# A change to a kernel

A Trainium2 kernel in raw Bass. Each change is traced through the code before it is run; then its result is given, and at the end why.

## The inputs

From the reference program:

~~~python
D_MODEL = 1024
BATCH = 1
SEQ = 256
DEPTH = 1
CHUNK = 64
Q_BLOCK = 128
HEAD_DIM = 64
N_HEADS_A = 8
N_HEADS_B = 8
N_IDX_HEADS = 8
IDX_DIM = 64
MAX_SELECTED_KEYS = 256
ROT_DIM = HEAD_DIM // 4
ROPE_THETA = 500000.0
N_EXPERTS = 32
TOP_K = 4
D_EXPERT = D_MODEL
SWIGLU_LIMIT = 7.0
SWIGLU_ALPHA = 1.702
EXPERT_BLOCK = 256
RMS_EPS = 1e-6
PROJ_WIDTHS = (N_HEADS_A * HEAD_DIM, HEAD_DIM, HEAD_DIM, N_IDX_HEADS * IDX_DIM, IDX_DIM, N_IDX_HEADS, N_HEADS_B * HEAD_DIM, N_HEADS_B * HEAD_DIM, N_HEADS_B * HEAD_DIM, D_MODEL, D_MODEL)
D_PROJ = sum(PROJ_WIDTHS)
kernel_name = 'hybrid_dsa_stickbreak_moe_block'
_drawn_inputs = setup_inputs
def setup_inputs(seed: int = 0) -> dict:
    key = jax.random.key(seed)
    ks = jax.random.split(key, 16)
    def normal(k, shape, scale):
        return jax.random.normal(k, shape, jnp.float32) * scale
    L = DEPTH
    wa = N_HEADS_A * HEAD_DIM
    wb = N_HEADS_B * HEAD_DIM
    return {
        'x': normal(ks[0], (BATCH, SEQ, D_MODEL), 1.0),
        'norm_mix_g': 1.0 + normal(ks[1], (L, D_MODEL), 0.02),
        'w_in': normal(ks[2], (L, D_MODEL, D_PROJ), D_MODEL ** -0.5),
        'q_norm_g': 1.0 + normal(ks[3], (L, HEAD_DIM), 0.02),
        'k_norm_g': 1.0 + normal(ks[4], (L, HEAD_DIM), 0.02),
        'w_proj_a': normal(ks[5], (L, wa, D_MODEL), wa ** -0.5),
        'w_proj_b': normal(ks[6], (L, wb, D_MODEL), wb ** -0.5),
        'w_out': normal(ks[7], (L, D_MODEL, D_MODEL), D_MODEL ** -0.5),
        'norm_ffn_g': 1.0 + normal(ks[8], (L, D_MODEL), 0.02),
        'w_router': normal(ks[9], (L, D_MODEL, N_EXPERTS), D_MODEL ** -0.5),
        'b_router': normal(ks[10], (L, N_EXPERTS), 0.01),
        'w_gate_up': normal(ks[11], (L, N_EXPERTS, D_MODEL, 2 * D_EXPERT), D_MODEL ** -0.5),
        'b_gate_up': normal(ks[12], (L, N_EXPERTS, 2 * D_EXPERT), 0.01),
        'w_down': normal(ks[13], (L, N_EXPERTS, D_EXPERT, D_MODEL), D_EXPERT ** -0.5),
        'b_down': normal(ks[14], (L, N_EXPERTS, D_MODEL), 0.01),
    }
def setup_inputs(seed=0):
    import zlib
    import numpy as np
    out = dict(_drawn_inputs(seed))
    spreads = {}
    factors = {'q_norm_g': 7.078, 'k_norm_g': 5.212, 'b_gate_up': 8.0, 'b_down': 8.0}
    for name, (base, spread) in spreads.items():
        noise = np.random.default_rng([zlib.crc32(name.encode()), seed]).standard_normal(out[name].shape)
        drawn = base * np.exp(spread * noise) if base else spread * noise
        out[name] = jnp.asarray(drawn.astype(out[name].dtype))
    for name, factor in factors.items():
        out[name] = (out[name] * factor).astype(out[name].dtype)
    return out
~~~

## The kernel

This version passes the check below. Parts that the changes do not touch are left out, as marked.

~~~python
from contextlib import ExitStack
import numpy as np
import concourse.bass as bass
from concourse import mybir
F32 = mybir.dt.float32
BF16 = mybir.dt.bfloat16
I32 = mybir.dt.int32
U32 = mybir.dt.uint32
ALU = mybir.AluOpType
ACT = mybir.ActivationFunctionType
AX_X = mybir.AxisListType.X
P = 128
D = 1024
KC = D // P
SEQ = 256
TB = SEQ // P
HD = 64
NH = 8
NP2 = NH // 2
SEL = 64
CHUNK = 64
ROT = 16
RH = ROT // 2
THETA = 500000.0
NE = 32
TOPK = 4
SLOTS = 64
GU, DN = 4, 2
TURNS = GU + DN
# ... lines 30 to 36 stand in the diff
EPS = 1e-6
LIMIT = 7.0
ALPHA = 1.702
NEG = -1e30
TAKEN = -3e38
NEVER = 3e38
HSCALE = HD ** -0.5
QA, KA, VA, QI, KI, WI = 0, 512, 576, 640, 1152, 1216
QB, KB, VB, GA, GB = 1224, 1736, 2248, 2760, 3784
NTM = 1224
C_ID, C_SLOT, C_ADM, C_CAUSAL, C_OFF, C_EYE = 0, 128, 256, 768, 1152, 1156
C_KEPT = 1188
# ... lines 49 to 51 left out
def shape_constants():
# ... lines 53 to 71 left out
    for b in range(TB):
        rows = slice(b * P, (b + 1) * P)
        c[:, C_COS + b * ROT:C_COS + (b + 1) * ROT] = np.concatenate([cos[rows], cos[rows]], 1)
        c[:, C_SINN + b * RH:C_SINN + (b + 1) * RH] = -sin[rows]
        c[:, C_SIN + b * RH:C_SIN + (b + 1) * RH] = sin[rows]
# ... lines 77 to 81 left out
UNIT_AT = [KC * sum(n for part in UNIT_COLS[:u] for _, n in part) for u in range(len(UNIT_COLS) + 1)]
GAINS = 5 * KC
XT_PARTS = ((0, 1), (1, 1), (2, 3), (5, 3))
def by_partition(w):
    return w.reshape(-1, P, w.shape[-1]).transpose(1, 0, 2)
def laid_out(inputs):
    w_in, w_out = inputs["w_in"][0], inputs["w_out"][0]
    g_mix, g_ffn = inputs["norm_mix_g"][0], inputs["norm_ffn_g"][0]
    pieces = [np.concatenate([w_in[:, a:a + n] for a, n in part], 1) for part in UNIT_COLS]
    gains = [g_mix.reshape(KC, P).T, g_ffn.reshape(KC, P).T,
             g_ffn.reshape(2, P, 4).transpose(1, 0, 2).reshape(P, KC),
             g_ffn.reshape(4, P, 2).transpose(1, 0, 2).reshape(P, KC), g_ffn.reshape(P, KC)]
    head_rows = np.concatenate([inputs["q_norm_g"][0], inputs["k_norm_g"][0], inputs["b_router"][0]])
    return {
        "x": inputs["x"],
        "xt": inputs["x"][0].T.reshape(KC, P, SEQ).transpose(1, 0, 2).reshape(P, KC * SEQ),
        "w_in": np.concatenate([by_partition(w).reshape(P, -1) for w in pieces], 1),
        "gains": np.concatenate(gains, 1),
        "head_rows": np.broadcast_to(head_rows, (P, head_rows.size)),
        "w_proj_a": inputs["w_proj_a"], "w_proj_b": inputs["w_proj_b"],
# ... lines 102 to 112 stand in the diff
        def sem(name):
            return ctx.enter_context(nc.semaphore(name))
        gate_up_room = sb("gate_up_room", [P, 16 * 2048])
        unit = gate_up_room[:, 0:8192].rearrange("p (a n) -> p a n", a=2)
        ring = gate_up_room[:, 8192:]
        cst = sb("cst", [P, C_KEPT])
        X = sb("X", [P, TB, D])
        odd_down = sb("odd_down", [P, 10240])
        even_down = sb("even_down", [P, 8192])
        gate_rest, norm_pair = odd_down[:, 0:6144], odd_down[:, 6144:10240]
        att_pair = even_down[:, 4096:8192]
        XR = norm_pair[:, 0:2048].rearrange("p (b n) -> p b n", b=TB)
# ... lines 125 to 171 left out
        sg, ysb = gflat[:, 1024:1536], gflat[:, 1536:2048]
        hT = hTf.rearrange("p (c r s) -> p c r s", c=4, r=2)
        ofl = cst[:, C_ADM:C_OFF]
        GT = ofl[:, 0:256]
# ... lines 176 to 183 left out
        gm_last, GT_last = xg, sg[:, 0:SEQ]
        hT_last = gm_last.rearrange("p (c r s) -> p c r s", c=4, r=2)
# ... lines 186 to 190 left out
        before, every = tab[:, 0, :], tab[:, 1, :]
# ... lines 192 to 206 left out
        Pp = ctx.enter_context(nc.psum_tensor("Pp", [P, 2, 512], F32))
        Ap = ctx.enter_context(nc.psum_tensor("Ap", [P, 4, 512], F32))
        Bp = ctx.enter_context(nc.psum_tensor("Bp", [P, 2, 512], F32))
        Gps, Ups, Yps, Tps = Pp[:, 0, :], Pp[:, 1, :], Bp[:, 0, :], Bp[:, 1, :]
        Rps = Bp[:, 0, 0:3 * NE].rearrange("p (z e) -> p z e", z=3)
        in_c, in_id, in_v, in_b, in_r = (sem(n) for n in ("in_c", "in_id", "in_v", "in_b", "in_r"))
        d_gb, s_zero, in_bd = sem("d_gb"), sem("s_zero"), sem("in_bd")
        in_x = [sem(f"in_x{b}") for b in range(TB)]
        unit_in = [sem(f"unit_in{u}") for u in range(14)]
        first_in = [sem(f"first_in{i}") for i in range(5)]
        in_xt = [sem(f"in_xt{i}") for i in range(len(XT_PARTS))]
        one_ok, v_dg, m_rb, m_first, v_sx = (sem(n) for n in ("one_ok", "v_dg", "m_rb", "m_first", "v_sx"))
        place_full = [sem(f"place_full{i}") for i in range(PLACES)]
        gu_used, dn_used = sem("gu_used"), sem("dn_used")
        v_chain = sem("v_chain")
        a_chain = sem("a_chain")
        g_chain = sem("g_chain")
        bias_ok, a_bsp, v_bsp = sem("bias_ok"), sem("a_bsp"), sem("v_bsp")
        in_g, p_half, v_gn = sem("in_g"), sem("p_half"), sem("v_gn")
        a_sq, v_ms, p_rt, v_xr = sem("a_sq"), sem("v_ms"), sem("p_rt"), sem("v_xr")
        g_tab, g_wr, v_hs = sem("g_tab"), sem("g_wr"), sem("v_hs")
        m_xt, a_xt, v_xt = sem("m_xt"), sem("a_xt"), sem("v_xt")
        m_half, a_half = sem("m_half"), sem("a_half")
        v_roti, v_rota = sem("v_roti"), sem("v_rota")
        m_ti, v_ti, m_ta, v_ta = sem("m_ti"), sem("v_ti"), sem("m_ta"), sem("v_ta")
        m_sc, a_relu, v_sum = sem("m_sc"), sem("a_relu"), sem("v_sum")
        m_lg, v_lg, a_ex, v_pr = sem("m_lg"), sem("v_lg"), sem("a_ex"), sem("v_pr")
        m_pt, v_pt, m_pv, v_pv = sem("m_pt"), sem("v_pt"), sem("m_pv"), sem("v_pv")
        m_bz, a_bl, v_bs = sem("m_bz"), sem("a_bl"), sem("v_bs")
        m_bc, v_ba, a_bp, m_bv, a_bo = sem("m_bc"), sem("v_ba"), sem("a_bp"), sem("m_bv"), sem("a_bo")
        a_sig, m_mg, v_mg, m_wo = sem("a_sig"), sem("m_mg"), sem("v_mg"), sem("m_wo")
        m_lr, v_tk, a_ge, v_as, m_rk, v_rk = (sem(n) for n in ("m_lr", "v_tk", "a_ge", "v_as", "m_rk", "v_rk"))
        m_g, a_g, v_gp = sem("m_g"), sem("a_g"), sem("v_gp")
        last_quarter = sem("last_quarter")
        last_half = [sem(f"last_half{i}") for i in range(2 * DN)]
        m_g0, d_x0, gu_first = sem("m_g0"), sem("d_x0"), sem("gu_first")
        d_oh, m_ga, d_xt, m_gu = sem("d_oh"), sem("m_ga"), sem("d_xt"), sem("m_gu")
        a_xg, m_tx = sem("a_xg"), sem("m_tx")
        d_gm, a_sg, d_act, m_ht, d_ht = sem("d_gm"), sem("a_sg"), sem("d_act"), sem("m_ht"), sem("d_ht")
# ... lines 246 to 251 stand in the diff
        def uview(u, n=512):
            flat = slot(2, 0, 4096) if u == 2 else unit[:, u % 2, :]
            return flat[:, 0:8 * n].rearrange("p (k n) -> p k n", k=8)
        def urows(u):
            flat = unit[:, 0, :] if u == 10 else slot(4, 0, 4096)
            return flat.rearrange("p (k n) -> p k n", k=4)
        def out_cols(hf):
            return slot(2 * hf, 0, 4096).rearrange("p (k n) -> p k n", k=KC)
        def unit_cols(u):
            return w_in[:, UNIT_AT[u]:UNIT_AT[u + 1]].rearrange("p (k n) -> p k n", k=KC)
        def out_src(hf):
            return w_out[:, 4096 * hf:4096 * hf + 4096].rearrange("p (k n) -> p k n", k=KC)
        units = [(uview(u, 200 if u == 1 else 512), unit_cols(u)) for u in range(10)]
        units += [(urows(10), rows(w_proj_a, 0)), (urows(11), rows(w_proj_b, 0)),
                  (out_cols(0), out_src(0)), (out_cols(1), out_src(1))]
        def gu_rows(e, d):
            return w_gate_up[0, e, d * 4 * P:(d + 1) * 4 * P, :].rearrange("(p h) n -> p (h n)", h=4)
        def whole_rows(e):
            return w_gate_up[0, e].rearrange("(p h) n -> p (h n)", h=KC)
        def gu_src(e, i):
            return gu_rows(e, i // 2)[:, (i % 2) * 4096:(i % 2 + 1) * 4096]
        def first_src(i):
            return w_gate_up[0, 0, i * 2 * P:(i + 1) * 2 * P, :].rearrange("(p h) n -> p (h n)", h=2)
        def dn_src(e, s):
            return w_down[0, e, s * 4 * P:(s + 1) * 4 * P, :].rearrange("(p h) n -> p (h n)", h=4)
        def dn_rows(e):
            return w_down[0, e].rearrange("(p h) n -> p (h n)", h=8)
# ... lines 279 to 285 left out
        def place(e, i):
            if i >= GU:
                return downs[e % 2][:, (i - GU) * 4096:(i - GU + 1) * 4096]
            return quads[e % 2 * 2 + i // 2][:, (i % 2) * 4096:(i % 2 + 1) * 4096]
        def full(e, i):
            return place_full[e % 2 * TURNS + i]
        def signals(e, i):
            if i < GU and e in JOINED:
                return 1 if i == 0 else 0
            if e in (WHOLE if i < GU else EIGHT):
                return 1 - i % 2
            return 2 if (e, i) in ((0, 5), (1, 4), (1, 5), (2, 0)) else 1
        def full_count(e, i):
            return 16 * sum(signals(n, i) for n in range(e % 2, e + 1, 2))
        def by_rows(e):
            return e != 0 and e != BREAK
        def row_gathers(e):
            return sum(by_rows(i) for i in range(e + 1))
        def features(t, k):
            return t[:, (k // 4) * 512:(k // 4 + 1) * 512].rearrange("p (j h) -> p h j", h=4)[:, k % 4, :]
        def first_features(t, k):
            return t[:, (k // 2) * 256:(k // 2 + 1) * 256].rearrange("p (j h) -> p h j", h=2)[:, k % 2, :]
        def first_tokens(r):
            return (Tps[:, 0:256], Yps[:, 256:512])[r].rearrange("p (c s) -> p c s", c=4)
        def at_slots(k):
            return ((k % 4) * 2 + k // 4) * SLOTS
        block = ctx.enter_context(nc.Block())
        @block.sync
        def _(sp):
            def load_first(i, k, n):
                dst, src = units[0]
                sp.dma_start(dst[:, k:k + n, :], src[:, k:k + n, :]).then_inc(first_in[i], 16)
            def load_unit(u):
                dst, src = units[u]
                sp.dma_start(dst, src).then_inc(unit_in[u], 16)
            load_first(0, 0, 1)
            load_first(1, 1, 1)
            load_first(2, 2, 2)
            for b in range(TB):
                sp.dma_start(X[:, b, :], x[0, b * P:(b + 1) * P, :]).then_inc(in_x[b], 16)
# ... lines 326 to 331 stand in the diff
                    return whole_rows(e)[:, i * 4096:(i + 1) * 4096]
                return gu_src(e, i) if e else first_src(i)
            def load(e, i, done=None):
                sp.dma_start(place(e, i), source(e, i)).then_inc(done or full(e, i), 16)
            def load_half(e, i, h, done=None):
                part = slice(2048 * h, 2048 * h + 2048)
                sp.dma_start(place(e, i)[:, part], source(e, i)[:, part]).then_inc(done or full(e, i), 16)
            def load_quad(e, d):
                sp.dma_start(quads[e % 2 * 2 + d], gu_rows(e, d)).then_inc(full(e, 2 * d), 16)
            for u in range(11):
                if u >= 3:
                    sp.wait_ge(m_half, 4 if u == 3 else 2 if u == 4 else 2 * (u - 1))
                if u:
                    load_unit(u)
                if u == 1:
                    sp.dma_start(cst[:, P:], consts[:, P:C_KEPT]).then_inc(in_c, 16)
                    sp.dma_start(cst_once, consts[:, C_KEPT:]).then_inc(in_c, 16)
                if u == 2:
                    sp.wait_ge(m_rb, 1)
                    for s in range(3):
                        sp.dma_start(BG[32 * s:32 * s + 32, :], b_gate_up[0]).then_inc(in_b, 16)
                if u == 3:
                    sp.dma_start(wide_router[:, 0:KC * NE], w_router).then_inc(in_r, 16)
# ... lines 355 to 359 left out
            def released(e, i):
                if i < GU - 1:
                    sp.wait_ge(gu_used, (e - 2) * (GU - 1) + i + 1)
                elif i == GU - 1:
                    sp.wait_ge(m_gu, e - 1)
                elif i < TURNS - 1:
                    sp.wait_ge(dn_used, (e - 2) * (DN - 1) + i - GU + 1)
                else:
                    sp.wait_ge(m_y, e - 1)
            def load_gate_up(e):
                if e in JOINED:
                    released(e, GU - 1)
# ... lines 372 to 387 left out
            def load_down(e):
                if e in EIGHT:
                    released(e, TURNS - 1)
                    sp.dma_start(downs[e % 2], dn_rows(e)).then_inc(full(e, GU), 16)
                    return
                for i in range(GU, TURNS):
# ... lines 394 to 423 left out
            with sp.If(most > SLOTS):
                for i in range(TURNS):
                    sp.wait_ge(full(BREAK, i), full_count(BREAK, i))
                with sp.Fori(0, NE) as e:
                    sp.wait_ge(o_pe, e * (6 * OB) + 1)
                    for i in range(GU):
                        sp.dma_start(place(BREAK, i), whole_rows(e)[:, i * 4096:(i + 1) * 4096]).then_inc(o_full, 16)
                    for s in range(DN):
                        sp.dma_start(place(BREAK, GU + s), dn_rows(e)[:, s * 4096:(s + 1) * 4096]).then_inc(o_full, 16)
                sp.wait_ge(o_pe, NE * 6 * OB + 1)
                for i in range(TURNS):
                    load(BREAK, i, o_full)
            for e in range(BREAK + 2, NE - 2):
                load_gate_up(e)
                load_down(e)
            for e in (NE - 2, NE - 1):
                load_gate_up(e)
            for e in (NE - 2, NE - 1):
                for i in range(GU, TURNS):
                    released(e, i)
                    load_half(e, i, 0, last_half[(e - NE + 2) * DN + i - GU])
                    if (e, i) == (NE - 1, TURNS - 1):
                        for q, done in ((2, last_quarter), (3, full(e, i))):
                            part = slice(1024 * q, 1024 * q + 1024)
# ... lines 448 to 456 stand in the diff
            nc.gpsimd.memset(every_one, 1.0).then_inc(one_ok, 1)
            nc.gpsimd.memset(mhalf[:, :], -0.5).then_inc(p_half, 1)
            nc.gpsimd.memset(ONEB[:, :], 1.0).then_inc(bias_ok, 1)
            nc.gpsimd.memset(wide_router[:, KC * NE:], 0.0)
            def inverse_root(n, count, c):
                pool.wait_ge(v_ms, count)
                nc.gpsimd.tensor_tensor(sm[:, 40 + c:40 + c + n], sm[:, 20 + c:20 + c + n], mhalf[:, 0:n], ALU.pow)\
                    .then_inc(p_rt, 1)
            pool.wait_ge(p_half, 1)
            inverse_root(1, 1, 0)
            inverse_root(1, 2, 1)
            inverse_root(18, 3, 0)
# ... lines 469 to 479 left out
        def _(pe):
            mm, tr = nc.tensor.matmul, nc.tensor.transpose
# ... lines 482 to 490 left out
            def token_half(u, b, n):
# ... lines 492 to 494 left out
                for k in range(KC):
                    if u == 1 and b == 0:
                        pe.wait_ge(v_sx, k + 1)
                    last = mm(bank[:, 0:n], XT[:, k, b * P:(b + 1) * P], uview(u, n)[:, k, :],
                              start=k == 0, stop=k == KC - 1)
                close_half(last)
            def column_half(u, hf):
# ... lines 502 to 504 left out
                for t in range(2):
                    for k in range(KC):
                        c = (2 * hf + t) * P
                        last = mm(bank[:, t * SEQ:(t + 1) * SEQ], uview(u)[:, k, c:c + P], XT[:, k, :],
# ... lines 509 to 511 left out
            for _ in range(8):
                mm(Bp[:, 1, 0:P], every_one, every_one, start=True, stop=True, skip_group_check=True)
            def root_rows():
                pe.wait_ge(v_dg, 1)
                for b in range(TB):
                    last = mm(Bp[:, 0, b * P:(b + 1) * P], every_one, root_diag[:, b, :], start=True, stop=True,
                              skip_group_check=True)
                last.then_inc(m_rb, 1)
            def first_unit():
                for k in range(KC):
# ... lines 522 to 524 left out
                    for b in range(TB):
                        last = mm(Pp[:, b, :], XT[:, k, b * P:(b + 1) * P], uview(0)[:, k, :],
# ... lines 527 to 538 left out
            def query_key_transposes(q0, kbank):
                for b in range(TB):
                    for j in range(NP2):
                        tr(Ap[:, q0 + j // 2, (j % 2) * SEQ + b * P:(j % 2) * SEQ + (b + 1) * P],
# ... lines 543 to 546 left out
            query_key_transposes(0, Ap[:, 2, :]).then_inc(m_ti, 1)
            def head_products(qT, kT, b, base, nk):
                for j in range(NP2):
                    for r in range(2):
                        h = slice(64 * r, 64 * r + 64)
                        if nk == SEQ:
                            dst = Ap[:, 2 * r + j // 2, (j % 2) * SEQ:(j % 2 + 1) * SEQ]
                        else:
                            dst = Ap[:, base + r, j * P:(j + 1) * P]
                        last = mm(dst, qT[h, j, b * P:(b + 1) * P], kT[h, 0:nk], start=True, stop=True)
                return last
            def b_logits(p):
                if p >= 1:
                    pe.wait_ge(a_bo, p)
                for r in range(2):
                    h = slice(64 * r, 64 * r + 64)
                    mm(Bp[:, r, 0:SEQ], KBT[h, p, 0:P], QBT[h, p, :], start=True, stop=False, skip_group_check=True)
                for r in range(2):
                    h = slice(64 * r, 64 * r + 64)
                    last = mm(Bp[:, r, SEQ:384], KBT[h, p, P:SEQ], QBT[h, p, P:SEQ], start=False, stop=False,
                              skip_group_check=True)
                last.then_inc(m_bz, 1)
            def b_sums(p):
                pe.wait_ge(v_bs, p + 1)
                for r in range(2):
                    mm(Bp[:, r, 0:384], lneg, SPt[:, r, :], start=False, stop=False, skip_group_check=True)
                    last = mm(Bp[:, r, P:SEQ], oneg, SPt[:, r, SEQ:384], start=False, stop=True,
                              skip_group_check=True)
                last.then_inc(m_bc, 1)
            def b_values(p):
                pe.wait_ge(a_bp, p + 1)
                for r in range(2):
                    c = slice((2 * p + r) * HD, (2 * p + r + 1) * HD)
                    mm(Bp[64 * r:64 * r + 64, 0, 0:SEQ], VBt[:, 0, c], ET[:, r, 0:SEQ], start=True, stop=False,
                       skip_group_check=True)
                for r in range(2):
                    c = slice((2 * p + r) * HD, (2 * p + r + 1) * HD)
                    last = mm(Bp[64 * r:64 * r + 64, 0, P:SEQ], VBt[:, 1, c], ET[:, r, SEQ:384], start=False,
                              stop=True, skip_group_check=True)
                last.then_inc(m_bv, 1)
            def turn_probabilities(b, count):
# ... lines 588 to 591 left out
                for r in range(2):
                    for kb in range(b + 1):
                        for j in range(NP2):
                            c = (r * NP2 + j) * nk + kb * P
                            last = tr(Ap[:, r * (b + 1) + kb, j * P:(j + 1) * P], W1[:, c:c + P], ident)
                last.then_inc(m_pt, 1)
            def a_values(b, bank, count):
                pe.wait_ge(v_pt, count)
                for kb in range(b + 1):
                    for r in range(2):
                        c = (r * (b + 1) + kb) * 512
                        last = mm(Ap[64 * r:64 * r + 64, bank, :], TM[:, kb, VA:VA + HD], W2[:, c:c + 512],
                                  start=kb == 0, stop=kb == b, skip_group_check=True)
# ... lines 605 to 649 left out
            for c in range(KC):
# ... lines 651 to 654 left out
                for ab, (u, o) in enumerate(((10, OAT), (11, OBT))):
                    pe.wait_ge(unit_in[u], 16)
                    for j in range(NP2):
                        last = mm(Pp[:, c % 2, ab * SEQ:(ab + 1) * SEQ], urows(u)[:, j, c * P:(c + 1) * P],
                                  o[:, j, :], start=j == 0, stop=j == NP2 - 1)
                last.then_inc(m_mg, 1)
            def out_projection(b, hf, c0=0, c1=KC):
                for c in range(c0, c1):
# ... lines 663 to 666 left out
                    last = mm(Ap[:, 2 * b + hf, :], XT[:, c, b * P:(b + 1) * P], out_cols(hf)[:, c, :],
                              start=c == 0, stop=c == KC - 1)
                if c1 == KC:
                    last.then_inc(m_wo, 1)
            def turn_h(b, i):
                pe.wait_ge(v_hs, 2 * b + i + 1)
                bank = Bp[:, i, :] if b == 0 else Ap[:, i, :]
                for k in range(4 * i, 4 * i + 4):
                    last = tr(bank[:, (k % 4) * P:(k % 4 + 1) * P], X[:, b, k * P:(k + 1) * P], ident)
                last.then_inc(m_xt, 1)
            def router_products(b, i):
                pe.wait_ge(a_xt, 1 + 2 * b + i)
                for k in range(4 * i, 4 * i + 4):
                    last = mm(Pp[:, 0, b * P:(b + 1) * P], XT[:, k, b * P:(b + 1) * P],
                              wide_router[:, k * NE:k * NE + P],
                              start=k == 0, stop=k == KC - 1, skip_group_check=True)
# ... lines 683 to 697 left out
            mm(Rps[:, 0, :], before, AS[:, 0, :], start=True, stop=True, skip_group_check=True).then_inc(m_rk, 1)
            router_products(1, 0)
            turn_h(1, 1)
            def gather_first(b, r):
                for k in range(4 * r, 4 * r + 4):
                    last = mm(first_tokens(r)[:, k % 4, :], first_features(X[:, b, :], k), OH[:, b, :],
                              start=b == 0 and k == 0, stop=b == 1, skip_group_check=True)
                return last
            def biases(e):
                for q in range(4):
                    mm((Gps, Ups)[q // 2][64 * (q % 2):64 * (q % 2) + 64, :], SELE[:, :],
                       quarter(e, bias3, q), start=True, stop=False, skip_group_check=True)
# ... lines 710 to 712 left out
            mm(Rps[:, 1, :], every, AS[:, 0, :], start=False, stop=False, skip_group_check=True)
            mm(Rps[:, 2, :], every, AS[:, 0, :], start=False, stop=False, skip_group_check=True)
            gather_first(0, 1)
            pe.wait_ge(v_as, 2)
            mm(Rps[:, 1, :], before, AS[:, 1, :], start=False, stop=True, skip_group_check=True)
            mm(Rps[:, 2, :], every, AS[:, 1, :], start=False, stop=True, skip_group_check=True).then_inc(m_rk, 1)
# ... lines 719 to 724 left out
            def all_down_biases():
# ... lines 726 to 729 left out
                for b in range(TB):
                    scatter(b, results=sg)
            def gather(out_bank):
                for k in range(KC):
                    for b in range(TB):
                        last = mm(out_bank[:, at_slots(k):at_slots(k) + SLOTS],
                                  X[:, b, :].rearrange("p (j h) -> p h j", h=KC)[:, k, :], OH[:, b, :],
                                  start=b == 0, stop=b == 1)
                return last
            def gather_rows(e, out_bank):
                for b in range(TB):
                    for r in range(2):
                        part = X[:, b, r * 512:(r + 1) * 512]
                        if e in JOINED:
                            part = X[:, b, :].rearrange("p (j z h) -> p z j h", z=2, h=4)[:, r]
                        last = mm(out_bank[64 * r:64 * r + 64, :], OH[:, b, :], part,
                                  start=b == 0, stop=b == 1, skip_group_check=True)
# ... lines 747 to 752 left out
            def gate_up(e, w, k):
                for q in range(4):
                    last = mm((Gps, Ups)[q // 2][64 * (q % 2):64 * (q % 2) + 64, :], xT[:, k % 4, k // 4, :],
                              quarter(e, w, q), start=False, stop=k == KC - 1, skip_group_check=True)
                return last
            def turn_act(bank=Yps):
# ... lines 759 to 761 left out
            def down(w, s, bank=Yps, turned=hT, c0=0, c1=4):
                for c in range(c0, c1):
                    for hf in range(2):
                        last = mm(bank[64 * hf:64 * hf + 64, :], turned[:, c, s, :],
                                  w[:, c * 1024 + hf * 512:][:, 0:512], start=s == 0 and c == 0,
                                  stop=s == DN - 1 and c == 3, skip_group_check=True)
                return last
# ... lines 769 to 771 left out
            def scatter(b, start=False, stop=False, gates=GT, results=ysb):
                for hf in range(2):
                    h = slice(64 * hf, 64 * hf + 64)
                    last = mm(Ap[:, 2 * b + hf, :], gates[h, b * P:(b + 1) * P], results[h, :],
                              start=start, stop=stop, skip_group_check=True)
                return last
            def piece(e, i):
                if signals(e, i):
                    pe.wait_ge(full(e, i), full_count(e, i))
                return place(e, i)
# ... lines 782 to 787 left out
            def add_h():
                for b in range(TB):
                    for hf in range(2):
                        mm(Ap[:, 2 * b + hf, :], ident, X[:, b, hf * 512:(hf + 1) * 512], start=False, stop=False,
                           skip_group_check=True)
            def scatter_expert(e):
                pe.wait_ge(a_y, e + 1)
                pe.wait_ge(a_gt, e + 1)
                for b in range(TB):
                    last = scatter(b, start=e == 0)
                return last
            def overflow():
                with pe.Fori(0, NE) as e:
                    with pe.Fori(0, OB) as j:
# ... lines 802 to 805 left out
                        pe.wait_ge(o_full, e * (TURNS * 16) + TURNS * 16)
                        biases(BREAK)
                        for k in range(KC):
                            last = gate_up(BREAK, place(BREAK, k // 2)[:, (k % 2) * 2048:(k % 2 + 1) * 2048], k)
# ... lines 810 to 813 left out
                        for s in range(DN):
                            last = down(place(BREAK, GU + s), s)
# ... lines 816 to 818 left out
                        for b in range(TB):
                            last = scatter(b)
                        last.then_inc(o_pe, 1)
                pe.wait_ge(o_full, 16 * (NE * TURNS + TURNS))
            def gate_up_expert(e):
                if e:
                    pe.wait_ge(d_xt, e + 1)
                    pe.wait_ge(a_gt, e)
# ... lines 827 to 829 left out
                for k in range(KC):
                    if e == 0 and k == 4:
                        pe.wait_ge(d_xt, 1)
                    if k % 2 == 0:
                        w = piece(e, k // 2)
# ... lines 835 to 841 left out
            def expert(e):
# ... lines 843 to 856 left out
                for s in range(DN):
                    last = down(piece(e, GU + s), s)
                    last.then_inc(m_y if s == DN - 1 else dn_used, 1)
            for e in range(BREAK):
                expert(e)
            scatter_expert(BREAK - 1)
            all_down_biases()
            pe.wait_ge(v_rk, 1)
            most = pe.value_load(CNT[0:1, 0:1], min_val=0, max_val=SEQ)
            with pe.If(most > SLOTS):
                pe.sem_inc(o_pe, 1)
                overflow()
            gather_expert(BREAK)
            def first_part(e, s, bank, turned):
                pe.wait_ge(last_half[(e - NE + 2) * DN + s], 16)
# ... lines 872 to 877 stand in the diff
                gather_expert(n)
                scatter_expert(e - 1)
                pe.wait_ge(d_gm, e + 1)
                pe.wait_ge(d_pg, e + 1)
                turn_gates().then_inc(m_gt, 1)
                turn_rows(n)
                pe.wait_ge(d_act, e + 1)
                turn_act().then_inc(m_ht, 1)
                gate_up_expert(n)
                pe.wait_ge(d_ht, e + 1)
                first_part(e, 0, Yps, hT)
                second_part(e, 0, Yps, hT).then_inc(dn_used, 1)
                pe.wait_ge(d_gm, n + 1)
                pe.wait_ge(d_pg, n + 1)
                turn_gates().then_inc(m_gt, 1)
                pe.wait_ge(d_act, n + 1)
                turn_act(Tps).then_inc(m_ht, 1)
# ... lines 895 to 911 stand in the diff
        @block.vector
        def _(dve):
            V = nc.vector
            chain = [0]
            def link(ins):
                chain[0] += 1
                ins.then_inc(v_chain, 1)
                dve.wait_ge(v_chain, chain[0])
            def rsqrt(ss, n, width, count):
                v, y, t = (sm[:, i:i + n] for i in (20, 40, 60))
                V.tensor_scalar(v, ss, 1.0 / width, EPS, ALU.mult, ALU.add).then_inc(v_ms, 1)
                dve.wait_ge(p_rt, count)
# ... lines 924 to 946 left out
            def mean_of_square(b):
                V.tensor_scalar(sm[:, 20 + b:21 + b], sm[:, b:b + 1], 1.0 / D, EPS, ALU.mult, ALU.add).then_inc(v_ms, 1)
# ... lines 949 to 955 left out
            for b in range(TB):
                dve.wait_ge(in_x[b], 16)
                link(V.tensor_tensor_reduce(squares, X[:, b, :], X[:, b, :], 1.0, 0.0, ALU.mult, ALU.add,
# ... lines 959 to 973 left out
            for q in (1, 2):
                r = slice(32 * q, 32 * q + 32)
# ... lines 976 to 990 left out
            V.tensor_copy(QIT, Ap[:, 0:2, :].rearrange("p a (j t) -> p (a j) t", j=2))
            V.tensor_copy(KIT, Ap[:, 2, 0:SEQ]).then_inc(v_ti, 1)
# ... lines 993 to 1062 left out
            V.tensor_copy(QAT[:, :, :], Ap[:, 2:4, :].rearrange("p a (j t) -> p (a j) t", j=2))
# ... lines 1064 to 1067 left out
            mask_logits(1, SEQ, Ap[:, :, :].rearrange("p a (j s) -> p (a j) s", j=2), 1)
# ... lines 1069 to 1073 left out
            out_of_bank(m_pt, 1, W2, Ap[:, :, :].rearrange("p a n -> p (a n)"), v_pt)
            b_softplus(2)
            b_argument(2)
            out_of_bank(m_pv, 1, OAT[:, :, P:SEQ], Ap[:, 0, :].rearrange("p (j q) -> p j q", j=NP2), v_pv)
            mask_logits(0, P, Ap[:, 2:4, :].rearrange("p a (j s) -> p (a j) s", j=NP2), 2)
# ... lines 1079 to 1081 left out
            out_of_bank(m_pt, 2, W2[:, 0:1024], Ap[:, 0:2, :].rearrange("p a n -> p (a n)"), v_pt)
            out_of_bank(m_pv, 2, OAT[:, :, 0:P], Ap[:, 2, :].rearrange("p (j q) -> p j q", j=NP2), v_pv)
# ... lines 1084 to 1091 left out
            def add_residual(b, hf):
                dve.wait_ge(m_wo, 2 * b + hf + 1)
                h = X[:, b, hf * 512:(hf + 1) * 512]
                V.tensor_tensor(h, h, Ap[:, 2 * b + hf, :], ALU.add).then_inc(v_hs, 1)
                dve.wait_ge(v_hs, 2 * b + hf + 1)
            def sum_squares(b, hf):
                h = X[:, b, hf * 512:(hf + 1) * 512]
                link(V.tensor_tensor_reduce(gm, h, h, 1.0, 0.0, ALU.mult, ALU.add, sm[:, 2 * b + hf:2 * b + hf + 1]))
            def guard_sum(b):
                link(V.tensor_scalar(sm[:, 2 * b:2 * b + 1], sm[:, 2 * b:2 * b + 1], EPS * D, None, ALU.add))
            def mean_square(b):
                V.tensor_scalar(sm[:, 20 + b:21 + b], sm[:, 2 * b + 1:2 * b + 2], sm[:, 2 * b:2 * b + 1], 1.0 / D, ALU.add,
# ... lines 1104 to 1120 left out
            def gates(b):
# ... lines 1122 to 1157 left out
            def take_tokens(e):
                gain = geight if e in JOINED else gpair
# ... lines 1160 to 1184 left out
            def swiglu_expert(e, gm=gm):
                dve.wait_ge(m_gu, e + 1)
                V.tensor_scalar(gm, Gps, LIMIT, None, ALU.min).then_inc(d_gm, 1)
                V.tensor_scalar(u1, Ups, LIMIT, -LIMIT, ALU.min, ALU.max).then_inc(d_loc, 1)
# ... lines 1189 to 1194 left out
            def turned_expert(e):
                dve.wait_ge(m_ht, e + 1)
                V.tensor_copy(hTf, Yps).then_inc(d_ht, 1)
            def overflow():
                dve.wait_ge(m_gt, BREAK)
                with dve.Fori(0, NE) as e:
                    with dve.Fori(0, OB) as j:
# ... lines 1202 to 1214 left out
                        V.tensor_scalar(u1, Ups, LIMIT, -LIMIT, ALU.min, ALU.max).then_inc(o_loc, 1)
# ... lines 1216 to 1222 left out
                        V.tensor_copy(hTf, Yps).then_inc(o_dve, 1)
# ... lines 1224 to 1232 left out
            for b in range(TB):
                last = gates(b)
# ... lines 1235 to 1245 left out
            with dve.If(most > SLOTS):
                overflow()
            select_expert(BREAK)
            take_expert(BREAK)
            for e in range(BREAK, NE - 2):
                expert(e)
            spread_expert(NE - 2)
            select_expert(NE - 1)
            swiglu_expert(NE - 2)
            take_expert(NE - 1)
            turned_expert(NE - 2)
            spread_expert(NE - 1)
# ... lines 1258 to 1266 stand in the diff
            nh = [0]
            def evacuate(*parts):
                act.wait_ge(m_half, nh[0] + 1)
                bank = Pp[:, nh[0] % 2, :]
                for i, (dst, a, n, scale) in enumerate(parts):
                    src = bank[:, a:a + n]
                    if len(dst.shape) == 3:
                        src = src.rearrange("p (j t) -> p j t", t=dst.shape[2])
                    ins = A(dst, src, ACT.Copy, scale=scale)
                ins.then_inc(a_half, 1)
                nh[0] += 1
            act.dma_start(gains[:, :], gain_rows).then_inc(in_g, 16)
# ... lines 1279 to 1281 left out
            act.dma_start(ident, consts[:, C_ID:C_ID + P]).then_inc(in_id, 16)
            act.wait_ge(p_half, 1)
            A(sm[:, 158:159], mhalf[:, 0:1], ACT.Copy)
# ... lines 1285 to 1292 left out
            A(bias3[:, :], BG[0:3 * NE, :], ACT.Copy).then_inc(a_bsp, 1)
            act.wait_ge(v_bsp, 2)
            A(bias3[64:96, :], BG[64:96, :], ACT.Copy).then_inc(a_bsp, 1)
            evacuate((TM[:, 0, QA:QA + 512], 0, 512, 1.0))
            A(bias3[32:64, :], BG[32:64, :], ACT.Copy).then_inc(a_bsp, 1)
# ... lines 1298 to 1300 left out
            A(bias3[64:96, :], BG[64:96, :], ACT.Copy).then_inc(bias_ok, 1)
            def relu(b, n, count):
                act.wait_ge(m_sc, count)
                A(W1[:, 0:n], Ap[:, 0:n // 512, :].rearrange("p a n -> p (a n)"), ACT.Relu).then_inc(a_relu, 1)
            def b_log(p):
                act.wait_ge(m_bz, p + 1)
                A(ET, Bp[:, :, 0:384], ACT.Abs).then_inc(a_chain, 1)
                act.wait_ge(a_chain, 2 * p + 1)
                A(ET, ET, ACT.Exp, scale=-1.0).then_inc(a_chain, 1)
                act.wait_ge(a_chain, 2 * p + 2)
                A(ET, ET, ACT.Ln, bias=1.0).then_inc(a_bl, 1)
            def b_exp(p):
                act.wait_ge(v_ba, p + 1)
                A(ET, NT, ACT.Exp).then_inc(a_bp, 1)
            def b_out(p):
                act.wait_ge(m_bv, p + 1)
                A(OBT[:, p, :], Bp[:, 0, 0:SEQ], ACT.Copy).then_inc(a_bo, 1)
            def a_exp(nk, count):
                act.wait_ge(v_lg, count)
                for h in range(NH):
                    A(W1[:, h * nk:(h + 1) * nk], W1[:, h * nk:(h + 1) * nk], ACT.Exp, bias=sm[:, 8 + h:9 + h],
# ... lines 1322 to 1357 left out
            for i in range(4):
                gi = G[:, 2 * i:2 * i + 2, :, :].rearrange("p c r t -> p (c r t)")
                A(gi, gi, ACT.Sigmoid).then_inc(a_sig, 1)
            for b in range(TB):
                for i in range(2):
                    act.wait_ge(m_xt, 1 + 2 * b + i)
                    bank = Bp[:, i, :] if b == 0 else Ap[:, i, :]
                    A(XT[:, 4 * i:4 * i + 4, b * P:(b + 1) * P], bank.rearrange("p (k t) -> p k t", k=4), ACT.Copy)\
                        .then_inc(a_xt, 1)
            for b in range(TB):
                act.wait_ge(v_tk, b + 1)
                A(EX[:, b, :], EX[:, b, :], ACT.Exp).then_inc(a_ge, 1)
            def expert(e):
                act.wait_ge(d_gm, e + 1)
                A(sg, gm, ACT.Sigmoid, scale=ALPHA).then_inc(a_sg, 1)
                if e + 1 < NE and by_rows(e + 1):
                    act.wait_ge(m_ga, e + 2)
                    A(xg, Tps, ACT.Copy).then_inc(a_xg, 1)
                act.wait_ge(m_gt, e + 1)
                A(GT, Gps[:, 0:SEQ], ACT.Copy).then_inc(a_gt, 1)
                if e == BREAK - 1:
                    act.wait_ge(s_zero, 1)
                    for hf in range(2):
                        act.dma_start(sg[64 * hf:64 * hf + NE, :], b_down[0, :, hf * 512:(hf + 1) * 512])\
                            .then_inc(in_bd, 16)
                act.wait_ge(m_y, e + 1)
                A(ysb, Yps, ACT.Copy).then_inc(a_y, 1)
            def overflow():
                with act.Fori(0, NE) as e:
                    with act.Fori(0, OB) as j:
                        n = e * OB + j
                        act.wait_ge(o_dve, n * 5 + 3)
                        A(sg, gm, ACT.Sigmoid, scale=ALPHA).then_inc(o_act, 1)
                        act.wait_ge(o_pe, n * 6 + 5)
                        A(ysb, Yps, ACT.Copy).then_inc(o_act, 1)
                        act.wait_ge(o_pe, n * 6 + 6)
                        A(GT, Gps[:, 0:SEQ], ACT.Copy).then_inc(o_act, 1)
# ... lines 1395 to 1397 left out
            A(GT, Gps[:, 0:SEQ], ACT.Copy).then_inc(a_g, 1)
# ... lines 1399 to 1402 left out
            def last_experts():
                e, n = NE - 2, NE - 1
                act.wait_ge(d_gm, e + 1)
                A(sg, gm, ACT.Sigmoid, scale=ALPHA).then_inc(a_sg, 1)
                act.wait_ge(m_ga, n + 1)
                A(xg, Tps, ACT.Copy).then_inc(a_xg, 1)
                act.wait_ge(m_gt, e + 1)
                A(GT, Gps[:, 0:SEQ], ACT.Copy).then_inc(a_gt, 1)
                act.wait_ge(d_gm, n + 1)
                A(sg, gm_last, ACT.Sigmoid, scale=ALPHA).then_inc(a_sg, 1)
                act.wait_ge(m_gt, n + 1)
                act.wait_ge(d_act, n + 1)
# ... lines 1415 to 1430 stand in the diff
    nc = bacc.Bacc("TRN2", target_bir_lowering=False, num_devices=1, dynamic_dma_scratch_size=2048)
    arrays, args = {}, []
    for name, laid in laid_out(inputs).items():
        a = np.ascontiguousarray(laid)
        arrays[f"in_{name}"] = a
        args.append(nc.dram_tensor(f"in_{name}", a.shape, mybir.dt.from_np(a.dtype), kind="ExternalInput").ap())
    args.append(nc.dram_tensor("out_h", (1, SEQ, D), F32, kind="ExternalOutput").ap())
    hybrid_block(nc, *args)
    r = run_bass_kernel_spmd(nc, [arrays], core_ids=[0])
    return r.results[0]["out_h"]
~~~

## The check

Each version is built for the chip and then run in the instruction-level simulator with its race detector on. The run must end, and the outputs must be finite and agree with the reference within bounds. A version can fail by a data race, a semaphore race, a deadlock, NaN or inf, wrong values, a read of memory that it has not written, or a refusal by the build. The simulator fills memory that was never written with NaN and refuses most reads of bytes that still belong to an earlier tile.

## Change 1, to the kernel above

~~~diff
--- before.py
+++ after.py
@@ -30,7 +30,7 @@
 PLACES = 12
 WHOLE = range(3, 28)
 EIGHT = range(6, 28)
-JOINED = range(6, 26)
+JOINED = range(6, 24)
 BREAK = 16
 OB = SEQ // SLOTS - 1
 FF = 1024
@@ -102,11 +102,13 @@
         "w_out": np.concatenate([by_partition(w_out[:, h:h + 512]).reshape(P, -1) for h in (0, 512)], 1),
         "w_router": by_partition(inputs["w_router"][0]).reshape(P, -1),
         "w_gate_up": inputs["w_gate_up"], "b_gate_up": inputs["b_gate_up"],
-        "w_down": inputs["w_down"], "b_down": inputs["b_down"],
+        "w_down": inputs["w_down"],
+        "w_last": inputs["w_down"][0, NE - 1].reshape(DN, P, 4, 2, 512).transpose(1, 3, 0, 2, 4).reshape(P, 8 * D),
+        "b_down": inputs["b_down"],
         "consts": shape_constants(),
     }
 def hybrid_block(nc, x, xt, w_in, gain_rows, head_rows, w_proj_a, w_proj_b, w_out,
-                 w_router, w_gate_up, b_gate_up, w_down, b_down, consts, out):
+                 w_router, w_gate_up, b_gate_up, w_down, w_last, b_down, consts, out):
     with ExitStack() as ctx:
         def sb(name, shape, dt=F32):
             return ctx.enter_context(nc.sbuf_tensor(name, shape, dt))
@@ -246,6 +248,7 @@
         d_loc, d_pg = sem("d_loc"), sem("d_pg")
         m_gt, a_gt, m_y, a_y = sem("m_gt"), sem("a_gt"), sem("m_y"), sem("a_y")
         o_full, o_pe, o_dve, o_act, o_loc = (sem(n) for n in ("o_full", "o_pe", "o_dve", "o_act", "o_loc"))
+        m_last, a_last = sem("m_last"), sem("a_last")
         m_end, v_out, a_out, outs = sem("m_end"), sem("v_out"), sem("a_out"), sem("outs")
         def rows(w, k0):
             return w[0].rearrange("(k p) n -> p k n", p=P)[:, k0:k0 + 4, :]
@@ -326,6 +329,8 @@
             load_first(3, 4, 2)
             load_first(4, 6, 2)
             def source(e, i):
+                if e == NE - 1 and i >= GU:
+                    return w_last[:, (i - GU) * 4096:(i - GU + 1) * 4096]
                 if i >= GU:
                     return dn_rows(e)[:, (i - GU) * 4096:(i - GU + 1) * 4096] if e in EIGHT else dn_src(e, i - GU)
                 if e in JOINED:
@@ -448,9 +453,10 @@
                             sp.dma_start(place(e, i)[:, part], source(e, i)[:, part]).then_inc(done, 16)
                     else:
                         load_half(e, i, 1)
-            for b in range(TB):
-                sp.wait_ge(v_out, b + 1)
-                sp.dma_start(out[0, b * P:(b + 1) * P, 0:512], X[:, b, 0:512]).then_inc(outs, 16)
+            for g in range(2):
+                part = slice(g * 512, g * 512 + 512)
+                sp.wait_ge(v_out, g + 1)
+                sp.dma_start(out[0, 0:P, part], X[:, 0, part]).then_inc(outs, 16)
             sp.wait_ge(outs, 64)
         @block.gpsimd
         def _(pool):
@@ -872,6 +878,23 @@
                 return down(place(e, GU + s), s, bank, turned, 0, 2)
             def second_part(e, s, bank, turned):
                 return down(piece(e, GU + s), s, bank, turned, 2, 4)
+            def last_down(g, s, c0, c1, w=None):
+                w = place(NE - 1, GU + g) if w is None else w
+                for c in range(c0, c1):
+                    for z in range(2):
+                        last = mm((Ups, Yps)[g][64 * z:64 * z + 64, 0:256], hT_last[:, c, s, :],
+                                  w[:, s * 2048 + c * 512 + z * 256:][:, 0:256], start=s == 0 and c == 0,
+                                  stop=s == 1 and c == 3, skip_group_check=True)
+                return last
+            def last_scatter(g):
+                pe.wait_ge(a_last, g + 1)
+                pe.wait_ge(a_gt, NE)
+                for b in range(TB):
+                    for z in range(2):
+                        h = slice(64 * z, 64 * z + 64)
+                        last = mm(Ap[:, 2 * b + g, z * 256:z * 256 + 256], GT_last[h, b * P:(b + 1) * P],
+                                  ysb[h, g * 256:g * 256 + 256], start=False, stop=True, skip_group_check=True)
+                    last.then_inc(m_end, 1)
             def last_experts():
                 e, n = NE - 2, NE - 1
                 gate_up_expert(e)
@@ -895,17 +918,17 @@
                 first_part(e, 1, Yps, hT)
                 second_part(e, 1, Yps, hT).then_inc(m_y, 1)
                 pe.wait_ge(d_ht, n + 1)
-                first_part(n, 0, Ups, hT_last)
+                pe.wait_ge(last_half[DN], 16)
+                last_down(0, 0, 0, 4)
                 scatter_expert(e)
-                second_part(n, 0, Ups, hT_last).then_inc(dn_used, 1)
-                first_part(n, 1, Ups, hT_last)
+                last_down(0, 1, 0, 4, piece(n, GU)).then_inc(m_last, 1)
+                pe.wait_ge(last_half[DN + 1], 16)
+                last_down(1, 0, 0, 4)
+                last_scatter(0)
                 pe.wait_ge(last_quarter, 16)
-                down(place(n, TURNS - 1), 1, Ups, hT_last, 2, 3)
-                down(piece(n, TURNS - 1), 1, Ups, hT_last, 3, 4).then_inc(m_y, 1)
-                pe.wait_ge(a_y, NE)
-                pe.wait_ge(a_gt, NE)
-                for b in range(TB):
-                    scatter(b, stop=True, gates=GT_last).then_inc(m_end, 1)
+                last_down(1, 1, 0, 2)
+                last_down(1, 1, 2, 4, piece(n, GU + 1)).then_inc(m_last, 1)
+                last_scatter(1)
             for e in range(BREAK, NE - 2):
                 expert(e)
             last_experts()
@@ -1258,9 +1281,9 @@
             swiglu_expert(NE - 1, gm_last)
             dve.wait_ge(m_ht, NE)
             V.tensor_copy(gm_last, Tps).then_inc(d_ht, 1)
-            for b in range(TB):
-                dve.wait_ge(m_end, b + 1)
-                V.tensor_copy(X[:, b, 0:512], Ap[:, 2 * b, :]).then_inc(v_out, 1)
+            for g in range(2):
+                dve.wait_ge(m_end, 2 * g + 1)
+                V.tensor_copy(X[:, 0, g * 512:g * 512 + 512], Ap[:, g, :]).then_inc(v_out, 1)
         @block.scalar
         def _(act):
             A = nc.scalar.activation
@@ -1415,16 +1438,17 @@
                 A(GT_last, Gps[:, 0:SEQ], ACT.Copy).then_inc(a_gt, 1)
                 act.wait_ge(m_y, e + 1)
                 A(ysb, Yps, ACT.Copy).then_inc(a_y, 1)
-                act.wait_ge(m_y, n + 1)
-                A(ysb, Ups, ACT.Copy).then_inc(a_y, 1)
             for e in range(BREAK, NE - 2):
                 expert(e)
             last_experts()
-            for b in range(TB):
-                act.wait_ge(m_end, b + 1)
-                A(X[:, b, 512:D], Ap[:, 2 * b + 1, :], ACT.Copy).then_inc(a_out, 1)
-                act.wait_ge(a_out, b + 1)
-                act.dma_start(out[0, b * P:(b + 1) * P, 512:D], X[:, b, 512:D]).then_inc(outs, 16)
+            for g in range(2):
+                part = slice(g * 512, g * 512 + 512)
+                act.wait_ge(m_last, g + 1)
+                A(ysb[:, g * 256:g * 256 + 256], (Ups, Yps)[g][:, 0:256], ACT.Copy).then_inc(a_last, 1)
+                act.wait_ge(m_end, 2 * g + 2)
+                A(X[:, 1, part], Ap[:, 2 + g, :], ACT.Copy).then_inc(a_out, 1)
+                act.wait_ge(a_out, g + 1)
+                act.dma_start(out[0, P:2 * P, part], X[:, 1, part]).then_inc(outs, 16)
 def kernel(**inputs):
     import concourse.bacc as bacc
     from concourse.bass_utils import run_bass_kernel_spmd
~~~

### Trace

1. The diff, hunk by hunk.
   - `JOINED` ends at 24, so experts 24 and 25 leave it.
   - A new DRAM input `w_last` joins the dict, and the signature gains it in the same position.
   - New semaphores are `m_last` and `a_last`.
   - `source` reads `w_last` for expert 31 when `i >= GU`.
   - SP's stores go by column group `g`, for token block 0 only.
   - PE gains `last_down` (Ups or Yps, columns 0:256) and `last_scatter` (Ap bank `2 * b + g`, in halves).
   - The PE tail is replaced. Expert 31's `dn_used` and `m_y` increments and its `a_y` wait go.
   - DVE copies Ap banks 0 and 1 into X block 0.
   - ACT drops expert 31's `ysb` copy, writes `ysb` in two column halves, and copies Ap banks 2 and 3 to X block 1.

2. Do experts 24 and 25 still load and count correctly? With `e in WHOLE` and not in `JOINED`, `signals` gives 1, 0, 1, 0. `load_quad(e, d)` increments `full(e, 2 * d)`, which matches. `full_count` sums the same function per parity, so expert 26's count at `i = 2` grows with it. Row order is chosen by `e in JOINED` in both `gather_rows` and `take_tokens`. The branches in `load_gate_up` and `gate_up_expert` are partly left out. Experts 26 and 27 already have the same set membership, and the printed functions agree with each other.

3. Is `w_last` laid out as it is read? A row of `w_down` is `s*512 + p*4 + h` and a column is `g*512 + n`. The reshape to (2, 128, 4, 2, 512) and the transpose (1, 3, 0, 2, 4) give, per partition, g, s, h, n, which is 8192 floats or `8 * D`. `source` takes the 4096 floats of group g. `last_down` indexes `s * 2048 + c * 512 + z * 256`, and its largest end is 2048+1536+256+256 = 4096. `hT_last[:, c, s, :]` pairs with row h = c, as `down` did with `dn_src`. The values agree.

4. Does each matmul wait for its part of the weights?
   - For g=0, half 0 is floats 0:2048, so s=0, under `last_half[DN]`. Half 1 is s=1, under `full(31, 4)`, and `piece(n, GU)` waits for it.
   - For g=1, half 0 is under `last_half[DN + 1]`.
   - Quarter 2 is floats 2048:3072, so s=1 with c 0 and 1, under `last_quarter`. Quarter 3 is c 2 and 3, under `full(31, 5)`.
   - The calls are `last_down(1, 1, 0, 2)` after `last_quarter` and `last_down(1, 1, 2, 4, piece(n, GU + 1))`. All are covered.

5. Do the removed increments starve a wait? For expert 31, `released` needs `dn_used` at 29+0+1 = 30 and `m_y` at 30. Experts 0 to 29 supply both. The printed waits for the 32nd `m_y` and the 32nd `a_y` are removed together with their increments.

6. Can the tail deadlock? PE runs `last_down(0, 1)`, which sets `m_last` to 1. ACT copies Ups and sets `a_last` to 1. PE runs `last_down(1, 0)`, then `last_scatter(0)` sets `m_end` to 1 and 2. DVE waits for 1, and ACT waits for 2. PE then sets `m_last` to 2, ACT sets `a_last` to 2, and `m_end` reaches 3 and 4. DVE's second wait is 3 and ACT's is 4. Two SP stores and two ACT stores give `outs` 64. No cycle appears.

7. Are Yps, Ups and `ysb` free when reused? `last_down(1, 0)` opens Yps with `start` after `scatter_expert(e)`, whose line `pe.wait_ge(a_y, e + 1)` shows that ACT has read expert 30's Yps. ACT overwrites `ysb[:, 0:256]` after `m_last` 1, which sits on a matmul issued after expert 30's scatter. The Trainium skill's TensorE page says matmuls start and complete in program order, so the old reads are over. The g=1 copy writes columns 256:512, which `last_scatter(0)` does not read. ACT reads Ups (Pp bank 1) while PE fills Yps (Bp bank 0), which are different banks.

8. Do the accumulate bits hold in `last_down`? z=0 writes partitions 0 to 63 and z=1 writes 64 to 127. Each opens with `start` on its own quadrants, so neither clears the other. These matmuls have K=128 and are column tiles, which may share a bank.

9. Do the matmuls of `last_scatter` keep apart in PSUM? For b=0, g=0:
   - z=0 takes `GT_last[0:64, 0:128]` and `ysb[0:64, 0:256]`, K=64 from partition 0, into `Ap[:, 0, 0:256]`.
   - z=1 takes partitions 64:128 of both operands, into `Ap[:, 0, 256:512]`.

   The outputs span all 128 partitions of the same bank. The input start partition selects the row tile, so these are row tiles 0 and 64. They are adjacent on PE with no wait between them.

10. Does disjointness of the columns help? The Trainium skill's PSUM page says different row tiles cannot access one bank at the same time and that software must synchronise them. It adds that such writes into one bank and quadrant raise `PSUM_COLLISION` at four or more fp32 columns per matmul. Here there are 256 columns. The TensorE page says matmuls with distinct row groups run concurrently, starting about 4 ns apart. In-order completion therefore does not separate their writes.

11. Does the unchanged code share banks this way? `scatter` writes `Ap[:, 2 * b + hf, :]`, so row half 0 always uses even banks and half 1 odd ones. `head_products` uses `2 * r + j // 2` or `base + r`, and `b_logits` uses `Bp[:, r, ...]`. Each keeps one bank per row half. The new `Ap[:, 2 * b + g, z * 256:z * 256 + 256]` breaks that in all four (g, b) pairs: banks 0, 2, 1, 3.

12. Are the remaining reads sound? DVE reads bank g after `m_end` 2g+1 while PE goes on to bank 2+g, so those differ. Writes to X follow the gathers that read X, because `m_end` sits on later matmuls. Operands are legal: N=256, fp32, one bank per output.

13. Weighing: weights, counts, stores and waits all close, so values in program order would be right. The one fault found is the pair of row-tiled matmuls into one bank in `last_scatter`, which nothing orders apart on every trip. Whether the race detector covers two writes of one engine is not shown by the printed lines, and that leaves a real chance of a pass. The forecast is a PSUM bank conflict, first met at `last_scatter(0)`, b=0, between z=0 and z=1.

Verdict before the run: it fails with a data race (chance of passing: 42 in 100).

### Result

The version failed with a data race.

~~~text
PsumBankConflict: PSUM bank conflict (core 0): PE WRITE(Ap) and the earlier PE WRITE(Ap) both use PSUM bank 2, partitions 0-31, and nothing orders them: the earlier instruction is PE instruction #2800 and engine PE is only synchronized with PE instructions through #2791. PSUM collision: two Tensor Engine matmuls from different row tiles (stationary operands at SBUF partitions 0 and 64, tiling mode 64x128) write the same PSUM bank quadrant (partitions 0-127 and 0-127) without ordering. The PE array runs different row tiles of one tiling mode concurrently; on trn2 this is NRT error 1004 (PSUM_COLLISION) at 4 or more fp32 columns per matmul and silently wrong sums at 1-2 columns.
Prior Instruction I-3856 :  PE Matmult wait:S[a_gt]>=32 out=[dt.float32@Ap_set:[[2048, 128], [1, 256]]] in=[dt.float32@odd_down_set+1536:[[10240, 64], [1, 256]], dt.float32@odd_down_set+1024:[[10240, 64], [1, 128]]] start_tensor_calc=False stop_tensor_calc=True tile_size=(64, 128) tile_position=(0, 0) 
Current Instruction I-3857 :  PE Matmult out=[dt.float32@Ap_set+256:[[2048, 128], [1, 256]]] in=[dt.float32@odd_down_set+656896:[[10240, 64], [1, 256]], dt.float32@odd_down_set+656384:[[10240, 64], [1, 128]]] start_tensor_calc=False stop_tensor_calc=True tile_size=(64, 128) tile_position=(64, 0)  update:S[m_end]++1
~~~

## Trying a fix

Step 9 found it: in `last_scatter(0)`, b=0, I-3856 (z=0, partition 0) and I-3857 (z=1, partition 64) both write `Ap[:, 0, ...]`, the message's PSUM bank 2. A repair must make every z=1 write wait for z=0's completion.

~~~diff
--- before.py
+++ after.py
@@ -249,5 +249,5 @@
         m_gt, a_gt, m_y, a_y = sem("m_gt"), sem("a_gt"), sem("m_y"), sem("a_y")
         o_full, o_pe, o_dve, o_act, o_loc = (sem(n) for n in ("o_full", "o_pe", "o_dve", "o_act", "o_loc"))
-        m_last, a_last = sem("m_last"), sem("a_last")
+        m_last, a_last, m_row = sem("m_last"), sem("a_last"), sem("m_row")
         m_end, v_out, a_out, outs = sem("m_end"), sem("v_out"), sem("a_out"), sem("outs")
         def rows(w, k0):
@@ -890,10 +890,14 @@
                 pe.wait_ge(a_last, g + 1)
                 pe.wait_ge(a_gt, NE)
-                for b in range(TB):
-                    for z in range(2):
-                        h = slice(64 * z, 64 * z + 64)
+                for z in range(2):
+                    h = slice(64 * z, 64 * z + 64)
+                    for b in range(TB):
                         last = mm(Ap[:, 2 * b + g, z * 256:z * 256 + 256], GT_last[h, b * P:(b + 1) * P],
                                   ysb[h, g * 256:g * 256 + 256], start=False, stop=True, skip_group_check=True)
-                    last.then_inc(m_end, 1)
+                        if z == 1:
+                            last.then_inc(m_end, 1)
+                    if z == 0:
+                        last.then_inc(m_row, 1)
+                        pe.wait_ge(m_row, g + 1)
             def last_experts():
                 e, n = NE - 2, NE - 1
~~~

Both z=0 matmuls finish before either z=1 matmul starts, so the two row tiles no longer meet in a bank. `m_row` reaches 1 and then 2, and `m_end` still reaches 4, each increment after its block's z=1 write. One more semaphore is needed, well within likely room. The remaining risk is a second fault that the first hid, such as the left-out loading branches for experts 24 and 25. A pass is expected. Chance of passing: 87 in 100.

The patched version passed the check.

The run confirms that separating the row tiles removes the conflict and that no second fault which the check reports stood behind it; the patched version was not run on a chip. `m_row` cures the fault and gives up the overlap of the two halves in each call. "A repair must make every z=1 write wait" is too strong: a separate bank for each row half, as in `scatter`, would serve too.

## Why change 1 failed

The deciding rule is in the message and on the Trainium skill's PSUM page: different row tiles may not access one bank at once, and software must order them. At 256 columns the page reports error 1004, so a run on a chip would end with that error; it is not only a rule of the checker. Before the change, `scatter` with `Ap[:, 2 * b + hf, :]` gave each half its own bank.

The trace in hindsight. Steps 9 and 10 decided it. Step 11 is false in "Each keeps one bank per row half": `head_products` with `nk == SEQ` uses `2 * r + j // 2`, so two banks per half (0 and 1, then 2 and 3). Its point, that no bank serves both halves within one call, stands. The doubt in step 13, whether the detector covers two writes of one engine, is settled for this case: it reports two matmuls from different row tiles. Step 2 rests partly on left-out branches of `load_gate_up` and `gate_up_expert`; the pass of the patched version, which keeps the shorter `JOINED`, bears it out.

To carry over. When a change re-indexes the PSUM output of matmuls of one tiling mode whose operands start at different partitions (here 0 and 64), check that the row tiles do not write the same PSUM bank quadrant or that a wait on the earlier tile's completion or an explicit drain separates them, since disjoint columns of one bank do not separate row tiles.
